# A change to a kernel

A Trainium2 kernel in raw Bass. Each change is traced through the code before it is run; then its result is given, and at the end why.

## The inputs

From the reference program:

~~~python
D_MODEL = 1024
BATCH = 1
SEQ = 1024
DEPTH = 2
DEC_BATCH = 8
DEC_SEQ = 16
PAST_LEN = 128
CHUNK = 64
Q_BLOCK = 128
ROPE_THETA = 10000.0
EPS = 1e-6
N_A = DEPTH // 2
N_B = DEPTH - N_A
A_HEADS = 8
A_HEAD_DIM = 64
A_V_DIM = 2 * A_HEAD_DIM
A_QK = 2 * A_HEADS * A_HEAD_DIM
A_WIDTH = A_HEADS * A_V_DIM
A_IN = 2 * A_QK + 2 * A_WIDTH
B_HEADS = 8
B_NOPE = 128
B_ROPE = 64
B_V = 128
B_WIDTH = B_HEADS * B_V
KV_LORA = 256
Q_LORA = 384
B_IN = Q_LORA + B_WIDTH
MLA_SCALE = (B_NOPE + B_ROPE) ** -0.5
kernel_name = 'yoco_diffattn_mla_stream_step'
_drawn_inputs = setup_inputs
def setup_inputs(seed: int = 0) -> dict:
    key = jax.random.key(seed)
    ks = jax.random.split(key, 24)
    nrm = lambda k, shape, scale: jax.random.normal(k, shape, jnp.float32) * scale
    gain = lambda k, shape: 1.0 + 0.02 * jax.random.normal(k, shape, jnp.float32)
    return {
        'x_prompt': nrm(ks[0], (BATCH, SEQ, D_MODEL), 1.0),
        'x_sample': nrm(ks[1], (DEC_BATCH, DEC_SEQ, D_MODEL), 1.0),
        'cache_k_a': nrm(ks[2], (N_A, DEC_BATCH, PAST_LEN, 2 * A_HEADS, A_HEAD_DIM), 1.0),
        'cache_v_a': nrm(ks[3], (N_A, DEC_BATCH, PAST_LEN, A_HEADS, A_V_DIM), 1.0),
        'cache_ckv': nrm(ks[4], (DEC_BATCH, PAST_LEN, KV_LORA), 1.0),
        'cache_kpe': nrm(ks[5], (DEC_BATCH, PAST_LEN, B_ROPE), 1.0),
        'norm_a': gain(ks[6], (N_A, D_MODEL)),
        'w_in_a': nrm(ks[7], (N_A, D_MODEL, A_IN), D_MODEL ** -0.5),
        'lam_a': nrm(ks[8], (N_A, 4, A_HEAD_DIM), 0.1),
        'subln_a': gain(ks[9], (N_A, A_V_DIM)),
        'w_out_a': nrm(ks[10], (N_A, A_WIDTH, D_MODEL), A_WIDTH ** -0.5),
        'norm_kv': gain(ks[11], (D_MODEL,)),
        'w_dkv': nrm(ks[12], (D_MODEL, KV_LORA + B_ROPE), D_MODEL ** -0.5),
        'norm_ckv': gain(ks[13], (KV_LORA,)),
        'w_ukv': nrm(ks[14], (KV_LORA, B_HEADS * (B_NOPE + B_V)), KV_LORA ** -0.5),
        'norm_b': gain(ks[15], (N_B, D_MODEL)),
        'w_in_b': nrm(ks[16], (N_B, D_MODEL, B_IN), D_MODEL ** -0.5),
        'norm_cq': gain(ks[17], (N_B, Q_LORA)),
        'w_uq': nrm(ks[18], (N_B, Q_LORA, B_HEADS * (B_NOPE + B_ROPE)), Q_LORA ** -0.5),
        'w_out_b': nrm(ks[19], (N_B, B_WIDTH, D_MODEL), B_WIDTH ** -0.5),
        'norm_f': gain(ks[20], (D_MODEL,)),
    }
def setup_inputs(seed=0):
    import zlib
    import numpy as np
    out = dict(_drawn_inputs(seed))
    spreads = {}
    factors = {'norm_a': 2.735,
     'subln_a': 5.778,
     'norm_kv': 2.782,
     'norm_ckv': 2.692,
     'norm_b': 8.0,
     'norm_cq': 8.0,
     'norm_f': 2.942}
    for name, (base, spread) in spreads.items():
        noise = np.random.default_rng([zlib.crc32(name.encode()), seed]).standard_normal(out[name].shape)
        drawn = base * np.exp(spread * noise) if base else spread * noise
        out[name] = __import__('jax').numpy.asarray(drawn.astype(out[name].dtype))
    for name, factor in factors.items():
        out[name] = (out[name] * factor).astype(out[name].dtype)
    return out
~~~

## The kernel

This version passes the check below. Parts that the changes do not touch are left out, as marked.

~~~python
from contextlib import ExitStack
import concourse.bass as bass
from concourse import mybir
F32 = mybir.dt.float32
F32R = mybir.dt.float32r
BF16 = mybir.dt.bfloat16
ALU = mybir.AluOpType
ACT = mybir.ActivationFunctionType
AX = mybir.AxisListType
P = 128
D = 1024
KC = D // P
TILES = 9
TOK = TILES * P
SAMPLE = 8
SLOTS = 17
HEADS = 8
# ... lines 18 to 20 left out
B_SCALE = (128 + 64) ** -0.5
KVL, QL, ROPE = 256, 384, 64
class Waits:
    def __init__(self, ahead=()):
        self.ahead = dict(ahead)
# ... lines 26 to 32 left out
def clear(nc, sems, ahead=()):
# ... lines 34 to 44 left out
def score_chunks(tile, bank0):
    n = len(key_tiles(tile)) * P
    k0 = key_tiles(tile)[0] * P
    parts = 3 if tile == SAMPLE else (2 if n > 512 else 1)
    w = n // parts
    return [(bank0 + j, k0 + j * w, w) for j in range(parts)]
# ... lines 51 to 53 left out
def f32(ap):
    return ap.bitcast(F32)
# ... lines 56 to 63 left out
        def sb(name, shape, dt=F32):
            return ctx.enter_context(nc.sbuf_tensor(name, shape, dt))
# ... lines 66 to 78 left out
        xn_ready, turned, hi_done, lo_done = sem("n_xn_ready"), sem("n_turned"), sem("n_hi_done"), sem("n_lo_done")
# ... lines 80 to 142 left out
    NG = [len(groups(SAMPLE if s == 0 else s - 1)) for s in range(9)]
    GP = [sum(NG[:s]) for s in range(9)]
    GH = sum(NG)
    ITEMS = KC + 2
    with ExitStack() as ctx:
        def sb(name, shape, dt=F32):
            return ctx.enter_context(nc.sbuf_tensor(name, shape, dt))
# ... lines 150 to 156 left out
        wh, wl = sb("a_wh", [P, 2, KC, 512], F32R), sb("a_wl", [P, 2, KC, 512], F32R)
        raw = sb("a_raw", [P, 4, 512])
        kh, kl = sb("a_kh", [P, SLOTS * P], F32R), sb("a_kl", [P, SLOTS * P], F32R)
        v = sb("a_v", [P, SLOTS, P])
        qh, ql = sb("a_qh", [P, 2, P], F32R), sb("a_ql", [P, 2, P], F32R)
# ... lines 162 to 166 left out
        gate = sb("a_gate", [P, 3, P])
        og = sb("a_og", [P, 2, P])
# ... lines 169 to 175 left out
        nmax = sb("a_nmax", [P, 2])
        sums, rinv, ratio = sb("a_sums", [P, 2, 2]), sb("a_rinv", [P, 2, 2]), sb("a_ratio", [P, 1])
# ... lines 178 to 180 left out
        sc = ps("a_sc", [P, 4, 512])
        tr = ps("a_tr", [P, 512])
        ops = ps("a_o", [P, 512])
        o_ps = ops[:, 0:P]
# ... lines 185 to 189 left out
        o_stored = [sem(f"a_o_stored{j}") for j in range(2)]
# ... lines 191 to 196 left out
        s_done, max_done, exp_done = sem("a_s_done"), sem("a_max_done"), sem("a_exp_done")
        inv_done, ratio_done, a_ready = sem("a_inv_done"), sem("a_ratio_done"), sem("a_a_ready")
        a_turned, aT_copied, pv_done = sem("a_a_turned"), sem("a_aT_copied"), sem("a_pv_done")
        squared, cchain, coef_ready, og_ready = sem("a_squared"), sem("a_cchain"), sem("a_coef_ready"), sem("a_og_ready")
        ahead = [(s, 1) for s in (pv_done, og_ready, proj_done, aT_copied, a_turned, qk_turned, a_ready)]
        ahead += [(s, 16) for s in k_stored + v_stored + o_stored]
        wait = Waits((s.name, n) for s, n in ahead)
        clear(nc, sems, ahead)
        block = ctx.enter_context(nc.Block())
        def tile_of(c):
            return SAMPLE if c % 9 == 0 else c % 9 - 1
        def gbase(c):
            return GH * (c // 9) + GP[c % 9]
# ... lines 210 to 213 left out
        def run_steps(eng, step, prologue=None):
# ... lines 215 to 291 left out
            def scores(i, m, mp):
                t = tile_of(m)
                if mp == 0:
                    wait(pe, qk_lo, i, 18, m + 1)
                    wait(pe, exp_done, i, 36, 2 * m)
                    if t == SAMPLE:
                        wait(pe, w_split, i, 2 * ITEMS, ITEMS * (m // 9 + 1))
                elif t == SAMPLE:
                    wait(pe, exp_done, i, 36, 2 * m + 1)
                for j, (bank, k0, n) in enumerate(score_chunks(t, 2 * mp if t != SAMPLE else 0)):
                    out = sc[:, bank, 0:n]
                    pe.matmul(out, qh[:, mp, :], kh[:, k0:k0 + n], start=True, stop=False)
                    pe.matmul(out, qh[:, mp, :], kl[:, k0:k0 + n], start=False, stop=False)
                    if t == SAMPLE:
                        r0 = k0 - SAMPLE * P
                        pe.matmul(out, consts["mask_q"][:, P:2 * P], consts["mask_k"][:, 64 + r0:64 + r0 + n],
                                  start=False, stop=False)
                    elif k0 + n == (t + 1) * P:
                        pe.matmul(sc[:, bank, n - 64:n], consts["mask_q"][:, 0:P], consts["mask_k"][:, 0:64],
                                  start=False, stop=False)
                    last = pe.matmul(out, ql[:, mp, :], kh[:, k0:k0 + n], start=False, stop=True)
                last.then_inc(s_done, 1)
            def turn_a(i, m, g):
                grp = groups(tile_of(m))
                if g >= len(grp):
                    return
                if g == 0:
                    wait(pe, a_ready, i, 18, m + 1)
                    if not (isinstance(i, int) and 18 * i + m + 2 > 72):
                        wait(pe, qk_lo, i, 18, m + 2)
                else:
                    wait(pe, aT_copied, i, 2 * GH, gbase(m) + g)
                for j in range(len(grp[g])):
                    c0 = (4 * g + j) * P
                    last = pe.transpose(tr[:, j * P:(j + 1) * P], p0[:, m % 2, c0:c0 + P], ident)
                last.then_inc(a_turned, 1)
            def values(i, m, g):
                t = tile_of(m)
                grp = groups(t)
                if g >= len(grp):
                    return
                if g == 0:
                    wait(pe, og_ready, i, 18, m)
                    if t == SAMPLE:
                        wait(pe, vc_loaded, i, 32, 16 * (m // 9 + 1))
                wait(pe, aT_copied, i, 2 * GH, gbase(m) + g + 1)
                for j, slot in enumerate(grp[g]):
                    n = 4 * g + j
                    last = pe.matmul(o_ps, aT[:, n, :], v[:, slot, :], start=(n == 0), stop=(n == len(key_tiles(t)) - 1))
                last.then_inc(pv_done, 1)
# ... lines 342 to 390 left out
            def copy_aT(i, m, g):
                grp = groups(tile_of(m))
                if g >= len(grp):
                    return
                n = len(grp[g])
                wait(act, a_turned, i, 2 * GH, gbase(m) + g + 1)
                wait(act, pv_done, i, 2 * GH, gbase(m))
                act.activation(aT[:, 4 * g:4 * g + n, :], tr[:, 0:n * P].rearrange("p (k n) -> p k n", k=n),
                               ACT.Copy).then_inc(aT_copied, 1)
# ... lines 400 to 566 left out
def project_b(nc, dram, xT, cqT, consts, ident):
# ... lines 568 to 572 left out
    with ExitStack() as ctx:
        def sb(n, shape, dt=F32):
            return ctx.enter_context(nc.sbuf_tensor(f"p_{n}", shape, dt))
# ... lines 576 to 579 left out
        wh, wl = sb("wh", [P, 2, KC, 384], F32R), sb("wl", [P, 2, KC, 384], F32R)
        raw = sb("raw", [P, 4, 384])
# ... lines 582 to 590 left out
        gate = sb("gate", [P, 2, 384])
        pj = ctx.enter_context(nc.psum_tensor("p_pj", [P, 2, 512], F32))
        tr = ctx.enter_context(nc.psum_tensor("p_tr", [P, 2, 512], F32))
# ... lines 594 to 601 left out
        turned, t_hi, t_lo = sem("turned"), sem("t_hi"), sem("t_lo")
# ... lines 603 to 605 left out
        def items_in(n):
            ch, t = n // TILES, n % TILES
            return [KC * (ch + 1) + t] if ch + 1 < len(CHUNKS) and t < KC else []
        @block.sync
        def _(sp):
            def load_item(j):
                ch, k = j // KC, j % KC
# ... lines 613 to 621 left out
            for n in range(STEPS + 1):
# ... lines 623 to 625 left out
                if n >= 1:
# ... lines 627 to 634 left out
                    elif kind == "g":
                        q = m - 2 * TILES
                        h0, nh = 3 * (q // TILES), CHUNKS[m // TILES][1] // P
# ... lines 638 to 644 left out
        def _(pe):
            for n in range(STEPS + 2):
                if n < STEPS:
                    ch, t = n // TILES, n % TILES
# ... lines 649 to 651 left out
                    for k in range(KC):
                        if t == 0:
                            pe.wait_ge(w_split, KC * ch + k + 1)
                        tok = (slice(None), k, slice(t * P, (t + 1) * P))
                        last = matmul3(pe, pj[:, n % 2, 0:w], (xTh[tok], xTl[tok]),
# ... lines 657 to 659 left out
                if TILES <= m < 2 * TILES:
# ... lines 661 to 664 left out
                    for k in range(3):
                        last = pe.transpose(tr[:, t % 2, k * P:(k + 1) * P], cqn[:, t % 2, k * P:(k + 1) * P], ident)
# ... lines 667 to 670 left out
        def _(act):
            def split(j):
                ch, k = j // KC, j % KC
# ... lines 674 to 677 left out
                act.activation(wh[:, ch % 2, k, 0:w], raw[:, j % 4, 0:w], ACT.Copy,
                               scale=gains[:, min(ch, 1), k:k + 1]).then_inc(hi_split, 1)
# ... lines 680 to 682 left out
            for n in range(STEPS + 3):
                m = n - 1
                if 0 <= m < 2 * TILES:
# ... lines 686 to 691 left out
                    act.activation(junk[:, 0:w], pj[:, m % 2, 0:w], ACT.Square, scale=w ** -0.5,
                                   accum_out=ssq[:, m:m + 1]).then_inc(squared, 1)
# ... lines 694 to 707 left out
        def _(dve):
            def split(j):
                ch, k = j // KC, j % KC
# ... lines 711 to 779 left out
def keys_and_rotary_queries(nc, dram, cqT, ckvT, kr, ident, consts):
    cqTh, cqTl = cqT
    ckvTh, ckvTl = ckvT
    with ExitStack() as ctx:
        def sb(n, shape, dt=F32):
            return ctx.enter_context(nc.sbuf_tensor(f"r_{n}", shape, dt))
# ... lines 786 to 790 left out
        wh, wl = sb("wh", [P, 3, 512], F32R), sb("wl", [P, 3, 512], F32R)
        gcq = sb("gcq", [P, 3])
# ... lines 793 to 799 left out
        pj = ctx.enter_context(nc.psum_tensor("r_pj", [P, 2, 512], F32))
        trk = ctx.enter_context(nc.psum_tensor("r_trk", [P, 2, 512], F32))
        trq = ctx.enter_context(nc.psum_tensor("r_trq", [P, 4, 512], F32))
        w_loaded, cache_loaded = sem("w_loaded"), sem("cache_loaded")
        k_loaded = [sem(f"k_loaded{j}") for j in range(2)]
        q_stored = [sem(f"q_stored{j}") for j in range(2)]
        w_hi, w_lo, c_hi, c_lo = sem("w_hi"), sem("w_lo"), sem("c_hi"), sem("c_lo")
# ... lines 807 to 812 left out
        def _(sp):
# ... lines 814 to 819 left out
            sp.dma_start(cs[:].rearrange("p t n -> p (t n)"), dram["cs"]).then_inc(w_loaded, 16)
            sp.dma_start(gcq[:], dram["norm_cq"]).then_inc(w_loaded, 16)
            sp.dma_start(wraw[:], dram["w_uqr"].rearrange("(k p) n -> p k n", p=P)).then_inc(w_loaded, 16)
# ... lines 823 to 825 left out
            for t in range(TILES):
# ... lines 827 to 829 left out
                sp.dma_start(dram["qr"].rearrange("(h p) t -> p h t", h=HEADS)[:, :, t * P:(t + 1) * P],
# ... lines 831 to 834 left out
        def _(pe):
            for n in range(TILES + 1):
                if n < TILES:
                    t = n
                    pe.wait_ge(w_lo, 3)
                    if t >= 2:
                        pe.wait_ge(rope_mul, t - 1)
                    for k in range(3):
                        tok = (slice(None), k, slice(t * P, (t + 1) * P))
                        last = matmul3(pe, pj[:, t % 2, :], (cqTh[tok], cqTl[tok]), (wh[:, k, :], wl[:, k, :]), k == 0, k == 2)
                    last.then_inc(proj_done, 1)
# ... lines 846 to 850 left out
                    for k in range(2):
                        last = pe.transpose(trk[:, t % 2, (2 + k) * P:(3 + k) * P], f32(kdup[:, t % 2, k, :]), ident)
                    last.then_inc(k_turned, 1)
                if n >= 1:
# ... lines 855 to 858 left out
                    for h in range(HEADS):
                        last = pe.transpose(trq[:, 2 * (t % 2) + h // 4, (h % 4) * P:(h % 4 + 1) * P],
                                            f32(stack[:, t % 2, h, :]), ident)
                        if h % 4 == 3:
                            last.then_inc(q_turned, 1)
        @block.scalar
        def _(act):
            act.wait_ge(w_loaded, 48)
            for k in range(3):
                act.activation(wh[:, k, :], wraw[:, k, :], ACT.Copy, scale=gcq[:, k:k + 1]).then_inc(w_hi, 1)
            for n in range(TILES + 2):
                if n < TILES:
# ... lines 871 to 874 left out
                    act.activation(kdup[:, t % 2, 0, :].rearrange("p (a n) -> p a n", a=2),
                                   kpe[:, t % 2, :].unsqueeze(1).to_broadcast([P, 2, ROPE]), ACT.Copy).then_inc(k_hi, 1)
                if n == 1:
                    act.wait_ge(cache_loaded, 16)
                    act.activation(ckvTh[:, :, 9 * P:SLOTS * P], cache[:, 0:2, :], ACT.Copy).then_inc(c_hi, 1)
                    act.activation(kr[:, 0, 9 * P:SLOTS * P], cache[:, 2, :], ACT.Copy).then_inc(c_hi, 1)
                if 1 <= n <= TILES:
# ... lines 882 to 884 left out
                    act.activation(ckvTh[:, :, at], trk[:, t % 2, 0:KVL].rearrange("p (k n) -> p k n", k=2), ACT.Copy)
                    act.activation(kr[:, :, at], trk[:, t % 2, KVL:512].rearrange("p (k n) -> p k n", k=2),
                                   ACT.Copy).then_inc(kt_hi, 1)
# ... lines 888 to 890 left out
                    act.activation(stack[:, t % 2, :, 0:ROPE], roped[:].rearrange("p (h n) -> p h n", h=HEADS), ACT.Copy,
                                   scale=B_SCALE).then_inc(q_hi, 1)
                if n >= 2:
# ... lines 894 to 896 left out
                    for j in range(2):
                        act.wait_ge(q_turned, 2 * t + j + 1)
                        act.activation(qstage[:, t % 2, 4 * j:4 * j + 4, :],
                                       trq[:, 2 * (t % 2) + j, :].rearrange("p (h n) -> p h n", h=4), ACT.Copy).then_inc(q_copied, 1)
        @block.vector
        def _(dve):
            dve.wait_ge(w_loaded, 48)
            for k in range(3):
                dve.wait_ge(w_hi, k + 1)
                dve.scalar_tensor_tensor(out=wl[:, k, :], in0=wraw[:, k, :], scalar=gcq[:, k:k + 1], in1=f32(wh[:, k, :]),
                                         op0=ALU.mult, op1=ALU.subtract).then_inc(w_lo, 1)
            for n in range(TILES + 1):
                if n < TILES:
                    t = n
                    dve.wait_ge(k_hi, t + 1)
                    dve.tensor_tensor(kdup[:, t % 2, 1, :].rearrange("p (a n) -> p a n", a=2),
                                      kpe[:, t % 2, :].unsqueeze(1).to_broadcast([P, 2, ROPE]),
                                      f32(kdup[:, t % 2, 0, :]).rearrange("p (a n) -> p a n", a=2), ALU.subtract).then_inc(k_lo, 1)
# ... lines 915 to 919 left out
                    dve.tensor_tensor(xcos[:].rearrange("p (b n) -> p b n", n=32), x, cos, ALU.mult)
                    x = pj[:, t % 2, :].rearrange("p (b n) -> p b n", n=64)
                    sin = cs[:, t, 32:96].unsqueeze(1).to_broadcast([P, 8, 64])
                    dve.tensor_tensor(xsin[:].rearrange("p (b n) -> p b n", n=64), x, sin, ALU.mult).then_inc(rope_mul, 1)
                if n == 1:
                    dve.wait_ge(c_hi, 2)
                    dve.tensor_tensor(ckvTl[:, :, 9 * P:SLOTS * P], cache[:, 0:2, :], f32(ckvTh[:, :, 9 * P:SLOTS * P]),
                                      ALU.subtract)
                    dve.tensor_tensor(kr[:, 1, 9 * P:SLOTS * P], cache[:, 2, :], f32(kr[:, 0, 9 * P:SLOTS * P]),
                                      ALU.subtract).then_inc(c_lo, 1)
                if n >= 1:
# ... lines 931 to 933 left out
                    dve.tensor_tensor(ckvTl[:, :, at], trk[:, t % 2, 0:KVL].rearrange("p (k n) -> p k n", k=2),
                                      f32(ckvTh[:, :, at]), ALU.subtract).then_inc(kt_lo, 1)
                    dve.wait_ge(q_hi, t + 1)
                    dve.scalar_tensor_tensor(out=stack[:, t % 2, :, ROPE:P], in0=roped[:].rearrange("p (h n) -> p h n", h=HEADS),
                                             scalar=B_SCALE, in1=f32(stack[:, t % 2, :, 0:ROPE]),
                                             op0=ALU.mult, op1=ALU.subtract).then_inc(q_lo, 1)
        @block.gpsimd
        def _(pool):
            for t in range(TILES):
                pool.wait_ge(rope_mul, t + 1)
                if t >= 1:
                    pool.wait_ge(q_lo, t)
                r, a, b = (z[:].rearrange("p (b h n) -> p b h n", h=2, n=32) for z in (roped, xcos, xsin))
                pool.tensor_tensor(r[:, :, 0, :], a[:, :, 0, :], b[:, :, 1, :], ALU.add)
                pool.tensor_tensor(r[:, :, 1, :], a[:, :, 1, :], b[:, :, 0, :], ALU.add).then_inc(rope_done, 1)
def layer_b_heads(nc, dram, cqT, ckvT, kr, ident, consts):
    NG = [len(groups(SAMPLE if s == 0 else s - 1)) for s in range(9)]
    GP = [sum(NG[:s]) for s in range(9)]
    GH = sum(NG)
# ... lines 953 to 959 stand in the diff
        def sb(n, shape, dt=F32):
            return ctx.enter_context(nc.sbuf_tensor(f"b_{n}", shape, dt))
        sems = []
        def sem(n):
            sems.append(ctx.enter_context(nc.semaphore(f"b_{n}")))
            return sems[-1]
# ... lines 966 to 973 stand in the diff
        p = sb("p", [P, 2, 9 * P])
        aT = sb("aT", [P, 9, P])
        og = sb("og", [P, 2, P])
        nmax, sums, rinv = sb("nmax", [P, 2]), sb("sums", [P, 2]), sb("rinv", [P, 2])
        sc = ctx.enter_context(nc.psum_tensor("b_sc", [P, 4, 512], F32))
        work = ctx.enter_context(nc.psum_tensor("b_work", [P, 3, 512], F32))
        ops = ctx.enter_context(nc.psum_tensor("b_o", [P, 512], F32))
        o_ps = ops[:, 0:P]
        gcq_loaded, w_loaded = sem("gcq_loaded"), sem("w_loaded")
        qr_loaded = [sem(f"qr_loaded{j}") for j in range(2)]
        o_stored = [sem(f"o_stored{j}") for j in range(2)]
        w_hi, w_lo, filled, hi_done, unit_read = sem("w_hi"), sem("w_lo"), sem("filled"), sem("hi_done"), sem("unit_read")
# ... lines 986 to 1044 stand in the diff
                    for k in range(2):
# ... lines 1046 to 1057 stand in the diff
                        last = matmul3(pe, bank[:, 0:n], (wh[:, 4 + k, cols], wl[:, 4 + k, cols]),
                                       (cqTh[:, k, at], cqTl[:, k, at]), k == 0, k == 2)
                last.then_inc(filled, 1)
            def scores(i, u):
# ... lines 1062 to 1077 stand in the diff
                                  start=False, stop=False)
                    elif k0 + n == (t + 1) * P:
                        pe.matmul(sc[:, bank, n - 64:n], consts["mask_q"][:, 0:P], consts["mask_k"][:, 0:64],
                                  start=False, stop=False)
                    pe.matmul(out, qr[:, hh, tok], kr[:, 0, keys], start=False, stop=False)
                    last = pe.matmul(out, qr[:, hh, tok], kr[:, 1, keys], start=False, stop=True)
                last.then_inc(s_done, 1)
            def turn_a(i, u, g):
                grp = groups(tile_of(u))
                if g >= len(grp):
                    return
                if g == 0:
                    wait(pe, exp_done, i, 18, u + 1)
                bank_free(pe, i, ("a", u, g))
                for j in range(len(grp[g])):
                    c0 = (4 * g + j) * P
                    last = pe.transpose(work[:, place[("a", u, g)] % 3, j * P:(j + 1) * P], p[:, u % 2, c0:c0 + P], ident)
                last.then_inc(a_turned, 1)
            def values(i, u, g):
                t = tile_of(u)
                grp = groups(t)
                if g >= len(grp):
                    return
                if g == 0:
                    wait(pe, og_ready, i, 18, u)
                wait(pe, aT_copied, i, 2 * GH, gbase(u) + g + 1)
                for j, slot in enumerate(grp[g]):
# ... lines 1105 to 1130 stand in the diff
            act.wait_ge(gcq_loaded, 16)
            def copy_aT(i, u, g):
                grp = groups(tile_of(u))
                if g >= len(grp):
                    return
                n = len(grp[g])
                wait(act, a_turned, i, 2 * GH, gbase(u) + g + 1)
# ... lines 1138 to 1217 stand in the diff
        def sb(n, shape, dt=F32):
            return ctx.enter_context(nc.sbuf_tensor(f"{name}_{n}", shape, dt))
        sems = []
        def sem(n):
            sems.append(ctx.enter_context(nc.semaphore(f"{name}_{n}")))
            return sems[-1]
        wh, wl = sb("wh", [P, KC, D], F32R), sb("wl", [P, KC, D], F32R)
        raw = sb("raw", [P, KC, D])
        oin, x1, xn = sb("oin", [P, 2, D]), sb("x1", [P, 2, D]), sb("xn", [P, D])
        oTh, oTl = sb("oTh", [P, 2, KC, P], F32R), sb("oTl", [P, 2, KC, P], F32R)
        gt = sb("gt", [P, D]) if gain is not None else None
        ssq, ms, rms = sb("ssq", [P, TILES]), sb("ms", [P, TILES]), sb("rms", [P, TILES])
        y = ctx.enter_context(nc.psum_tensor(f"{name}_y", [P, 2, 2, 512], F32))
        tps = ctx.enter_context(nc.psum_tensor(f"{name}_tps", [P, 4, 512], F32))
        w_loaded = [sem(f"w_loaded{k}") for k in range(KC)]
# ... lines 1233 to 1236 left out
        w_hi, w_lo = sem("w_hi"), sem("w_lo")
        turned, t_hi, t_lo = sem("turned"), sem("t_hi"), sem("t_lo")
# ... lines 1239 to 1250 left out
        at = {(k, t, j): 2 * n + j for n, (k, t) in enumerate(seq) for j in range(2)}
# ... lines 1252 to 1256 left out
        def _(sp):
            def load(t):
                if t >= 2:
                    sp.wait_ge(turned, at[("o", t - 2, 1)] + 1)
                sp.dma_start(oin[:, t % 2, :].rearrange("p (h n) -> p h n", h=HEADS), o[:, t * P:(t + 1) * P, :].rearrange("h p n -> p h n")).then_inc(o_loaded[t % 2], 16)
# ... lines 1262 to 1267 left out
            for k in range(KC):
                sp.dma_start(raw[:, k, 0:D], w[k * P:(k + 1) * P, :]).then_inc(w_loaded[k], 16)
# ... lines 1270 to 1272 left out
            for t in range(TILES):
                if gain is None:
                    sp.wait_ge(added, t + 1)
                    src = x1[:, t % 2, :]
                else:
                    sp.wait_ge(xn_ready, t + 1)
                    src = xn[:]
                sp.dma_start(x_next[t * P:(t + 1) * P, :], src).then_inc(stored[t % 2], 16)
# ... lines 1281 to 1285 left out
        def _(pe):
            def turn(kind, t):
# ... lines 1288 to 1291 left out
                for j in range(2):
# ... lines 1293 to 1295 left out
                    src = oin[:, t % 2, :] if kind == "o" else xn[:]
                    for k in range(4):
                        c0 = (4 * j + k) * P
                        last = pe.transpose(tps[:, n % 4, k * P:(k + 1) * P], src[:, c0:c0 + P], ident)
                    last.then_inc(turned, 1)
            turn("o", 0)
            for t in range(TILES):
# ... lines 1303 to 1305 left out
                for k in range(KC):
# ... lines 1307 to 1310 left out
                    for j in range(2):
                        if t == 0:
                            pe.wait_ge(w_lo, 2 * k + j + 1)
                        cols = slice(512 * j, 512 * j + 512)
                        last = matmul3(pe, y[:, t % 2, j, :], (oTh[:, t % 2, k, :], oTl[:, t % 2, k, :]),
                                       (wh[:, k, cols], wl[:, k, cols]), k == 0, k == KC - 1)
                last.then_inc(y_done, 1)
# ... lines 1318 to 1320 left out
        def _(act):
            def hi(kind, t):
                for j in range(2):
                    n = at[(kind, t, j)]
                    act.wait_ge(turned, n + 1)
                    if kind == "o" and t >= 2:
                        act.wait_ge(y_done, t - 1)
                    act.activation(half(kind, t, j, 0), tps[:, n % 4, :].rearrange("p (k n) -> p k n", k=4),
                                   ACT.Copy).then_inc(t_hi, 1)
            hi("o", 0)
            for k in range(KC):
                for j in range(2):
                    cols = slice(512 * j, 512 * j + 512)
                    act.wait_ge(w_loaded[k], 16)
                    act.activation(wh[:, k, cols], raw[:, k, cols], ACT.Copy).then_inc(w_hi, 1)
            for t in range(TILES):
# ... lines 1337 to 1341 left out
                if t >= 1:
                    act.wait_ge(xn_ready, t)
                    if xT_next is not None:
                        act.wait_ge(turned, at[("x", t - 1, 1)] + 1)
                    else:
                        act.wait_ge(stored[(t - 1) % 2], 16 * ((t - 1) // 2 + 1))
                act.activation(xn[:], x1[:, t % 2, :], ACT.Square, accum_out=ssq[:, t:t + 1]).then_inc(squared, 1)
# ... lines 1349 to 1351 left out
        def _(pool):
            for t in range(TILES):
                pool.wait_ge(squared, t + 1)
                pool.tensor_scalar(ms[:, t:t + 1], ssq[:, t:t + 1], 1.0 / D, EPS, ALU.mult, ALU.add).then_inc(ms_ready, 1)
# ... lines 1356 to 1358 left out
        def _(dve):
            def lo(kind, t):
                for j in range(2):
                    n = at[(kind, t, j)]
                    dve.wait_ge(t_hi, n + 1)
                    dve.tensor_tensor(half(kind, t, j, 1), tps[:, n % 4, :].rearrange("p (k n) -> p k n", k=4),
                                      f32(half(kind, t, j, 0)), ALU.subtract).then_inc(t_lo, 1)
# ... lines 1366 to 1390 left out
def build(nc, dram):
    with ExitStack() as ctx:
        def sb(name, shape, dt=F32):
            return ctx.enter_context(nc.sbuf_tensor(name, shape, dt))
# ... lines 1395 to 1417 left out
        with ExitStack() as layer:
# ... lines 1419 to 1424 left out
            kr = layer.enter_context(nc.sbuf_tensor("kr", [P, 2, SLOTS * P], F32R))
# ... lines 1426 to 1450 left out
def kernel(x_prompt, x_sample, cache_k_a, cache_v_a, cache_ckv, cache_kpe, norm_a, w_in_a, lam_a, subln_a, w_out_a,
# ... lines 1452 to 1483 left out
    dram = {k: nc.dram_tensor(f"in_{k}", a.shape, mybir.dt.from_np(a.dtype), kind="ExternalInput").ap()
            for k, a in arrays.items()}
    outs = {"y": (TOK, D), "k": (HEADS * TOK, P), "v": (HEADS * TOK, P), "ckv": (TOK, KVL), "kpe": (TOK, ROPE)}
    for k, shape in outs.items():
        dram[k] = nc.dram_tensor(f"out_{k}", shape, F32, kind="ExternalOutput").ap()
    for k, shape in {"x1": (TOK, D), "o": (HEADS * TOK, P), "g": (HEADS * TOK, P), "qr": (HEADS * P, TOK)}.items():
        dram[k] = nc.dram_tensor(f"scratch_{k}", shape, F32, kind="Internal").ap()
# ... lines 1491 to 1500 left out
~~~

## The check

Each version is built for the chip and then run in the instruction-level simulator with its race detector on. The run must end, and the outputs must be finite and agree with the reference within bounds. A version can fail by a data race, a semaphore race, a deadlock, NaN or inf, wrong values, a read of memory that it has not written, or a refusal by the build. The simulator fills memory that was never written with NaN and refuses most reads of bytes that still belong to an earlier tile. The race detector takes semaphore waits and drains, with what follows from them, as order. Queue order serves between TensorE's matmuls and transposes, except in the row-tile case below; on another engine it does not order a compute instruction's write after an earlier compute instruction's read, whatever the distance. It also counts as data races, when nothing orders them, two engines on one PSUM bank and 32-partition quadrant, reads included; two matmuls from different row tiles of one tiling mode into one bank and quadrant; and two Pool instructions in which different Q7 cores both read or both write the same 16 partitions, the cores being counted from each operand's start partition. A wait on an engine's compute instruction covers its earlier compute instructions. Most reads of SBUF or PSUM bytes last written under another tensor's name are refused, padding included.

## Change 1, to the kernel above

~~~diff
--- before.py
+++ after.py
@@ -953,7 +953,9 @@
     WCH = 7
     KEYS = [(j * 448, 448) for j in range(4)] + [(4 * 448, SLOTS * P - 4 * 448)]
     QUERIES = [(j * 384, 384) for j in range(3)]
-    PU = SLOTS + 2 * (len(KEYS) + len(QUERIES))
+    HU = len(KEYS) + len(QUERIES)
+    PU = SLOTS + 2 * HU
+    W_ORDER = (0, 1, 4, 5, 6, 2, 3)
     cqTh, cqTl = cqT
     ckvTh, ckvTl = ckvT
     with ExitStack() as ctx:
@@ -966,8 +968,8 @@
         raw = sb("raw", [P, WCH, 256])
         wh, wl = sb("wh", [P, WCH, 256], F32R), sb("wl", [P, WCH, 256], F32R)
         gcq = sb("gcq", [P, 3])
-        kh, kl = sb("kh", [P, SLOTS * P], F32R), sb("kl", [P, SLOTS * P], F32R)
-        qh, ql = sb("qh", [P, TOK], F32R), sb("ql", [P, TOK], F32R)
+        kh, kl = sb("kh", [P, 2, SLOTS * P], F32R), sb("kl", [P, 2, SLOTS * P], F32R)
+        qh, ql = sb("qh", [P, 2, TOK], F32R), sb("ql", [P, 2, TOK], F32R)
         v = sb("v", [P, SLOTS, 2, P])
         qr = sb("qr", [P, 2, TOK], F32R)
         gate = sb("gate", [P, 2, TILES, P])
@@ -986,59 +988,74 @@
         s_done, max_done, exp_done, a_turned, aT_copied, pv_done = (sem(n) for n in
             ("s_done", "max_done", "exp_done", "a_turned", "aT_copied", "pv_done"))
         inv_done, og_ready = sem("inv_done"), sem("og_ready")
-        ahead = [(s, 1) for s in (unit_read, exp_done, a_turned, aT_copied, pv_done, og_ready, s_done)]
+        ahead = [(exp_done, 2)] + [(s, 1) for s in (unit_read, a_turned, aT_copied, pv_done, og_ready, s_done)]
         ahead += [(s, 16) for s in o_stored]
         wait = Waits((s.name, n) for s, n in ahead)
         clear(nc, sems, ahead)
         block = ctx.enter_context(nc.Block())
+        kq = {hh: [("k", hh, j) for j in range(len(KEYS))] + [("q", hh, j) for j in range(len(QUERIES))] for hh in range(2)}
+        filler = {u: kq[1][u] for u in range(HU)} | {u: kq[0][u - 10] for u in range(10, 10 + HU - 1)} | {18: kq[0][-1]}
         order = [("v", s) for s in range(SLOTS)]
-        for hh in range(2):
-            order += [("k", hh, j) for j in range(len(KEYS))] + [("q", hh, j) for j in range(len(QUERIES))]
-            order += [("a", 9 * hh + s, g) for s in range(9) for g in range(NG[s])]
+        for u in range(19):
+            turned = [("a", u - 1, g) for g in range(NG[(u - 1) % 9])] if u >= 1 else []
+            unit_here = [filler[u]] if u in filler else []
+            order += unit_here + turned if u == 18 else turned + unit_here
         assert len(order) % 3 == 0
         place = {w: n for n, w in enumerate(order)}
-        units = [w for w in order if w[0] != "a"]
-        unit_at = {w: n for n, w in enumerate(units)}
+        unit_at = {w: n for n, w in enumerate(w for w in order if w[0] != "a")}
+        split_in = {9: (0, 1), 10: (2,), 11: (3,), 12: (4,), 13: (5,), 14: (6,)}
+        def wait_unit(eng, sem, i, w):
+            wait(eng, sem, i, PU, HU + unit_at[w] + 1)
+        def wait_hi(eng, i, w):
+            wait(eng, hi_done, i, 2 * HU, 2 * HU + kq[0].index(w) + 1 if w[1] == 0 else HU + kq[1].index(w) + 1)
         def tile_of(u):
             return SAMPLE if u % 9 == 0 else u % 9 - 1
         def gbase(u):
             return GH * (u // 9) + GP[u % 9]
         def bank0(u):
-            s = u % 9
-            return 0 if s % 2 == 0 else (3 if s == 1 else 2)
+            return 1 if u % 9 == 0 else (0 if u % 2 == (u // 9 + 1) % 2 else 2)
         def bank_free(pe, i, w):
             n = place[w] - 3
-            back = -1 if n < 0 else 0
-            last = order[n % len(order)]
+            while n >= 0 and isinstance(i, int) and order[n] in kq[0]:
+                n -= 3
+            if n < 0:
+                return
+            last = order[n]
             if last[0] == "a":
-                wait(pe, aT_copied, i, 2 * GH, 2 * GH * back + gbase(last[1]) + last[2] + 1) if back == 0 else \
-                    wait(pe, pv_done, i, 2 * GH, 0)
+                wait(pe, aT_copied, i, 2 * GH, gbase(last[1]) + last[2] + 1)
             else:
-                wait(pe, unit_read, i, PU, PU * back + unit_at[last] + 1)
+                wait_unit(pe, unit_read, i, last)
         def rounds(eng, body):
-            with eng.Fori(0, HEADS // 2) as i:
-                body(i)
+            with eng.Fori(0, HEADS // 2 - 1) as i:
+                body(i, False)
+            body(HEADS // 2 - 1, True)
         @block.sync
         def _(sp):
+            def load_weights(i):
+                sp.dma_start(raw[:].rearrange("p k n -> p (k n)"), dram["w_uk"][bass.ds(i * P, P), :]).then_inc(w_loaded, 16)
+            def load_head(i, hh):
+                sp.dma_start(f32(qr[:, hh, :]), dram["qr"][bass.ds(i * (2 * P) + hh * P, P), :]).then_inc(qr_loaded[hh], 16)
+                sp.dma_start(gate[:, hh, :, :], dram["g"][bass.ds(i * (2 * TOK) + hh * TOK, TOK), :]
+                             .rearrange("(t p) n -> p t n", p=P)).then_inc(qr_loaded[hh], 16)
             sp.dma_start(gcq[:], dram["norm_cq"]).then_inc(gcq_loaded, 16)
-            def body(i):
-                wrows = bass.ds(i * P, P)
-                sp.dma_start(raw[:].rearrange("p k n -> p (k n)"), dram["w_uk"][wrows, :]).then_inc(w_loaded, 16)
-                for hh in range(2):
-                    sp.dma_start(f32(qr[:, hh, :]), dram["qr"][bass.ds(i * (2 * P) + hh * P, P), :]).then_inc(qr_loaded[hh], 16)
-                    sp.dma_start(gate[:, hh, :, :], dram["g"][bass.ds(i * (2 * TOK) + hh * TOK, TOK), :]
-                                 .rearrange("(t p) n -> p t n", p=P)).then_inc(qr_loaded[hh], 16)
+            load_weights(0)
+            for hh in range(2):
+                load_head(0, hh)
+            def body(i, last):
                 for u in range(18):
                     wait(sp, og_ready, i, 18, u + 1)
                     rows = bass.ds(i * (2 * TOK) + (TOK * (u // 9) + tile_of(u) * P), P)
                     sp.dma_start(dram["o"][rows, :], og[:, u % 2, :]).then_inc(o_stored[u % 2], 16)
+                    if u == 0 and not last:
+                        load_weights(i + 1)
+                    if u % 9 == 8 and not last:
+                        load_head(i + 1, u // 9)
             rounds(sp, body)
             for s in o_stored:
                 wait(sp, s, 1, 16 * 36, 0)
         @block.tensor
         def _(pe):
             def unit(i, w):
-                bank_free(pe, i, w)
                 bank = work[:, place[w] % 3, :]
                 if w[0] == "v":
                     at = slice(w[1] * P, (w[1] + 1) * P)
@@ -1046,12 +1063,16 @@
                         last = matmul3(pe, bank[:, 0:256], (ckvTh[:, k, at], ckvTl[:, k, at]),
                                        (wh[:, 2 + k, :], wl[:, 2 + k, :]), k == 0, k == 1)
                 elif w[0] == "k":
+                    if w[1:] == (0, 0):
+                        wait(pe, w_lo, i, WCH, WCH + 2)
                     at, n = slice(KEYS[w[2]][0], sum(KEYS[w[2]])), KEYS[w[2]][1]
                     cols = slice(w[1] * P, (w[1] + 1) * P)
                     for k in range(2):
                         last = matmul3(pe, bank[:, 0:n], (wh[:, k, cols], wl[:, k, cols]),
                                        (ckvTh[:, k, at], ckvTl[:, k, at]), k == 0, k == 1)
                 else:
+                    if w[1:] == (0, 0):
+                        wait(pe, w_lo, i, WCH, WCH + 5)
                     at, n = slice(QUERIES[w[2]][0], sum(QUERIES[w[2]])), QUERIES[w[2]][1]
                     cols = slice(w[1] * P, (w[1] + 1) * P)
                     for k in range(3):
@@ -1062,16 +1083,16 @@
                 t, hh = tile_of(u), u // 9
                 tok = slice(t * P, (t + 1) * P)
                 if u % 9 == 0:
-                    wait(pe, unit_read, i, PU, unit_at[("q", hh, len(QUERIES) - 1)] + 1)
+                    wait(pe, unit_read, i, PU, HU + hh * (SLOTS + HU))
                     wait(pe, qr_loaded[hh], i, 32, 32)
-                    wait(pe, exp_done, i, 18, u)
-                else:
-                    wait(pe, exp_done, i, 18, u - 1)
+                wait(pe, exp_done, i, 18, u - 1)
                 for bank, k0, n in score_chunks(t, bank0(u)):
+                    if t == SAMPLE and bank == 2:
+                        wait(pe, exp_done, i, 18, u)
                     out, keys = sc[:, bank, 0:n], slice(k0, k0 + n)
-                    pe.matmul(out, qh[:, tok], kh[:, keys], start=True, stop=False)
-                    pe.matmul(out, qh[:, tok], kl[:, keys], start=False, stop=False)
-                    pe.matmul(out, ql[:, tok], kh[:, keys], start=False, stop=False)
+                    pe.matmul(out, qh[:, hh, tok], kh[:, hh, keys], start=True, stop=False)
+                    pe.matmul(out, qh[:, hh, tok], kl[:, hh, keys], start=False, stop=False)
+                    pe.matmul(out, ql[:, hh, tok], kh[:, hh, keys], start=False, stop=False)
                     if t == SAMPLE:
                         r0 = k0 - SAMPLE * P
                         pe.matmul(out, consts["mask_q"][:, P:2 * P], consts["mask_k"][:, 64 + r0:64 + r0 + n],
@@ -1105,26 +1126,36 @@
                     n = 4 * g + j
                     last = pe.matmul(o_ps, aT[:, n, :], v[:, slot, u // 9, :], start=(n == 0), stop=(n == len(key_tiles(t)) - 1))
                 last.then_inc(pv_done, 1)
-            def body(i):
+            def body(i, last):
                 wait(pe, w_lo, i, WCH, WCH)
+                wait(pe, pv_done, i, 2 * GH, 0)
+                wait(pe, unit_read, i, PU, HU)
                 for s in range(SLOTS):
+                    bank_free(pe, i, ("v", s))
                     unit(i, ("v", s))
-                for hh in range(2):
-                    for j in range(len(KEYS)):
-                        unit(i, ("k", hh, j))
-                    for j in range(len(QUERIES)):
-                        unit(i, ("q", hh, j))
-                    for s in range(10):
-                        u = 9 * hh + s
-                        if s < 9:
-                            scores(i, u)
-                        if s >= 1:
-                            turn_a(i, u - 1, 0)
-                            turn_a(i, u - 1, 1)
-                            values(i, u - 1, 0)
-                            turn_a(i, u - 1, 2)
-                            values(i, u - 1, 1)
-                            values(i, u - 1, 2)
+                for u in range(19):
+                    fill = [filler[u]] if u in filler and not (last and u >= 9) else []
+                    if u < 18:
+                        scores(i, u)
+                    if u == 18:
+                        for w in fill:
+                            bank_free(pe, i, w)
+                            unit(i, w)
+                    if u >= 1:
+                        for g in range(3):
+                            turn_a(i, u - 1, g)
+                    if u < 18:
+                        for w in fill:
+                            bank_free(pe, i, w)
+                            unit(i, w)
+                    if u >= 1:
+                        for g in range(3):
+                            values(i, u - 1, g)
+            for n, w in enumerate(kq[0]):
+                before = [m for m in range(n) if place[kq[0][m]] % 3 == place[w] % 3]
+                if before:
+                    pe.wait_ge(unit_read, 1 + before[-1] + 1)
+                unit(-1, w)
             rounds(pe, body)
         @block.scalar
         def _(act):
@@ -1138,80 +1169,98 @@
                 wait(act, pv_done, i, 2 * GH, gbase(u))
                 act.activation(aT[:, 4 * g:4 * g + n, :], work[:, place[("a", u, g)] % 3, 0:n * P].rearrange("p (k n) -> p k n", k=n),
                                ACT.Copy).then_inc(aT_copied, 1)
-            def body(i):
-                act.wait_ge(w_loaded, i * 16 + 16)
-                wait(act, s_done, i, 18, 0)
-                for k in range(WCH):
-                    scale = gcq[:, k - 4:k - 3] if k >= 4 else 1.0
-                    act.activation(wh[:, k, :], raw[:, k, :], ACT.Copy, scale=scale).then_inc(w_hi, 1)
-                for hh in range(2):
-                    for w in [("k", hh, j) for j in range(len(KEYS))] + [("q", hh, j) for j in range(len(QUERIES))]:
-                        c0, n = (KEYS if w[0] == "k" else QUERIES)[w[2]]
-                        wait(act, filled, i, PU, unit_at[w] + 1)
-                        if w[0] == "k":
-                            if w[2] == 0:
-                                wait(act, s_done, i, 18, 9 * hh)
-                            act.activation(kh[:, c0:c0 + n], work[:, place[w] % 3, 0:n], ACT.Copy).then_inc(hi_done, 1)
-                        else:
-                            act.activation(qh[:, c0:c0 + n], work[:, place[w] % 3, 0:n], ACT.Copy, scale=B_SCALE).then_inc(hi_done, 1)
-                    for s in range(10):
-                        u = 9 * hh + s
-                        if s < 9:
-                            t = tile_of(u)
-                            ch = score_chunks(t, bank0(u))
-                            n = ch[0][2] * len(ch)
-                            wait(act, max_done, i, 18, u + 1)
-                            wait(act, a_turned, i, 2 * GH, gbase(u - 1) if u >= 1 else 0)
-                            act.activation(p[:, u % 2, 0:n].rearrange("p (b n) -> p b n", b=len(ch)),
-                                           sc[:, ch[0][0]:ch[0][0] + len(ch), 0:ch[0][2]], ACT.Exp,
-                                           bias=nmax[:, u % 2:u % 2 + 1], accum_out=sums[:, u % 2:u % 2 + 1]).then_inc(exp_done, 1)
-                        if s >= 1:
-                            for g in range(3):
-                                copy_aT(i, u - 1, g)
+            def split_weights(i, n):
+                k = W_ORDER[n]
+                if n == 0:
+                    wait(act, w_loaded, i, 16, 32)
+                    wait_unit(act, filled, i, kq[1][-1])
+                scale = gcq[:, k - 4:k - 3] if k >= 4 else 1.0
+                act.activation(wh[:, k, :], raw[:, k, :], ACT.Copy, scale=scale).then_inc(w_hi, 1)
+            def unit_hi(i, w):
+                c0, n = (KEYS if w[0] == "k" else QUERIES)[w[2]]
+                src = work[:, place[w] % 3, 0:n]
+                wait_unit(act, filled, i, w)
+                if w[0] == "k" and w[2] == 0:
+                    wait(act, s_done, i, 18, 0 if w[1] else 9)
+                if w[0] == "k":
+                    act.activation(kh[:, w[1], c0:c0 + n], src, ACT.Copy).then_inc(hi_done, 1)
+                else:
+                    act.activation(qh[:, w[1], c0:c0 + n], src, ACT.Copy, scale=B_SCALE).then_inc(hi_done, 1)
+            def body(i, last):
+                for u in range(19):
+                    if u >= 1:
+                        for g in range(3):
+                            copy_aT(i, u - 1, g)
+                    if u < 18:
+                        ch = score_chunks(tile_of(u), bank0(u))
+                        n = ch[0][2] * len(ch)
+                        wait(act, max_done, i, 18, u + 1)
+                        wait(act, a_turned, i, 2 * GH, gbase(u - 1) if u >= 1 else 0)
+                        act.activation(p[:, u % 2, 0:n].rearrange("p (b n) -> p b n", b=len(ch)),
+                                       sc[:, ch[0][0]:ch[0][0] + len(ch), 0:ch[0][2]], ACT.Exp,
+                                       bias=nmax[:, u % 2:u % 2 + 1], accum_out=sums[:, u % 2:u % 2 + 1]).then_inc(exp_done, 1)
+                    if u in filler and not (last and u >= 9):
+                        unit_hi(i, filler[u])
+                    if not last:
+                        for n in split_in.get(u, ()):
+                            split_weights(i, n)
+            for n in range(WCH):
+                split_weights(-1, n)
+            for w in kq[0]:
+                unit_hi(-1, w)
             rounds(act, body)
         @block.vector
         def _(dve):
             dve.wait_ge(gcq_loaded, 16)
-            def body(i):
-                for k in range(WCH):
-                    wait(dve, w_hi, i, WCH, k + 1)
-                    if k >= 4:
-                        dve.scalar_tensor_tensor(out=wl[:, k, :], in0=raw[:, k, :], scalar=gcq[:, k - 4:k - 3],
-                                                 in1=f32(wh[:, k, :]), op0=ALU.mult, op1=ALU.subtract).then_inc(w_lo, 1)
-                    else:
-                        dve.tensor_tensor(wl[:, k, :], raw[:, k, :], f32(wh[:, k, :]), ALU.subtract).then_inc(w_lo, 1)
+            def split_weights(i, n):
+                k = W_ORDER[n]
+                wait(dve, w_hi, i, WCH, WCH + n + 1)
+                if k >= 4:
+                    dve.scalar_tensor_tensor(out=wl[:, k, :], in0=raw[:, k, :], scalar=gcq[:, k - 4:k - 3],
+                                             in1=f32(wh[:, k, :]), op0=ALU.mult, op1=ALU.subtract).then_inc(w_lo, 1)
+                else:
+                    dve.tensor_tensor(wl[:, k, :], raw[:, k, :], f32(wh[:, k, :]), ALU.subtract).then_inc(w_lo, 1)
+            def unit_lo(i, w):
+                c0, n = (KEYS if w[0] == "k" else QUERIES)[w[2]]
+                src = work[:, place[w] % 3, 0:n]
+                wait_hi(dve, i, w)
+                if w[0] == "k":
+                    dve.tensor_tensor(kl[:, w[1], c0:c0 + n], src, f32(kh[:, w[1], c0:c0 + n]), ALU.subtract).then_inc(unit_read, 1)
+                else:
+                    dve.scalar_tensor_tensor(out=ql[:, w[1], c0:c0 + n], in0=src, scalar=B_SCALE, in1=f32(qh[:, w[1], c0:c0 + n]),
+                                             op0=ALU.mult, op1=ALU.subtract).then_inc(unit_read, 1)
+            def body(i, last):
                 wait(dve, pv_done, i, 2 * GH, 0)
                 for s in range(SLOTS):
-                    wait(dve, filled, i, PU, unit_at[("v", s)] + 1)
+                    wait_unit(dve, filled, i, ("v", s))
                     dve.tensor_copy(v[:, s, :, :].rearrange("p h n -> p (h n)"), work[:, place[("v", s)] % 3, 0:256]).then_inc(unit_read, 1)
-                for hh in range(2):
-                    for w in [("k", hh, j) for j in range(len(KEYS))] + [("q", hh, j) for j in range(len(QUERIES))]:
-                        c0, n = (KEYS if w[0] == "k" else QUERIES)[w[2]]
-                        src = work[:, place[w] % 3, 0:n]
-                        nh = hh * (len(KEYS) + len(QUERIES)) + (w[2] if w[0] == "k" else len(KEYS) + w[2])
-                        wait(dve, hi_done, i, PU - SLOTS, nh + 1)
-                        if w[0] == "k":
-                            dve.tensor_tensor(kl[:, c0:c0 + n], src, f32(kh[:, c0:c0 + n]), ALU.subtract).then_inc(unit_read, 1)
-                        else:
-                            dve.scalar_tensor_tensor(out=ql[:, c0:c0 + n], in0=src, scalar=B_SCALE, in1=f32(qh[:, c0:c0 + n]),
-                                                     op0=ALU.mult, op1=ALU.subtract).then_inc(unit_read, 1)
-                    wait(dve, qr_loaded[hh], i, 32, 32)
-                    for s in range(10):
-                        u = 9 * hh + s
-                        if s < 9:
-                            ch = score_chunks(tile_of(u), bank0(u))
-                            wait(dve, s_done, i, 18, u + 1)
-                            dve.tensor_reduce(nmax[:, u % 2:u % 2 + 1], sc[:, ch[0][0]:ch[0][0] + len(ch), 0:ch[0][2]], AX.XY,
-                                              ALU.max, negate=True).then_inc(max_done, 1)
-                        if s >= 1:
-                            m = u - 1
-                            wait(dve, exp_done, i, 18, m + 1)
-                            dve.reciprocal(rinv[:, m % 2:m % 2 + 1], sums[:, m % 2:m % 2 + 1]).then_inc(inv_done, 1)
-                            wait(dve, inv_done, i, 18, m + 1)
-                            wait(dve, pv_done, i, 2 * GH, gbase(m) + NG[m % 9])
-                            wait(dve, o_stored[m % 2], i, 144, 16 * (m // 2))
-                            dve.scalar_tensor_tensor(out=og[:, m % 2, :], in0=o_ps, scalar=rinv[:, m % 2:m % 2 + 1],
-                                                     in1=gate[:, hh, tile_of(m), :], op0=ALU.mult, op1=ALU.mult).then_inc(og_ready, 1)
+                for u in range(19):
+                    if u < 18:
+                        ch = score_chunks(tile_of(u), bank0(u))
+                        wait(dve, s_done, i, 18, u + 1)
+                        dve.tensor_reduce(nmax[:, u % 2:u % 2 + 1], sc[:, ch[0][0]:ch[0][0] + len(ch), 0:ch[0][2]], AX.XY,
+                                          ALU.max, negate=True).then_inc(max_done, 1)
+                    if u >= 1:
+                        m = u - 1
+                        wait(dve, exp_done, i, 18, m + 1)
+                        dve.reciprocal(rinv[:, m % 2:m % 2 + 1], sums[:, m % 2:m % 2 + 1]).then_inc(inv_done, 1)
+                    if u in filler and not (last and u >= 9):
+                        unit_lo(i, filler[u])
+                    if not last:
+                        for n in split_in.get(u, ()):
+                            split_weights(i, n)
+                    if u >= 1:
+                        if m % 9 == 0:
+                            wait(dve, qr_loaded[m // 9], i, 32, 32)
+                        wait(dve, inv_done, i, 18, m + 1)
+                        wait(dve, pv_done, i, 2 * GH, gbase(m) + NG[m % 9])
+                        wait(dve, o_stored[m % 2], i, 144, 16 * (m // 2))
+                        dve.scalar_tensor_tensor(out=og[:, m % 2, :], in0=o_ps, scalar=rinv[:, m % 2:m % 2 + 1],
+                                                 in1=gate[:, m // 9, tile_of(m), :], op0=ALU.mult, op1=ALU.mult).then_inc(og_ready, 1)
+            for n in range(WCH):
+                split_weights(-1, n)
+            for w in kq[0]:
+                unit_lo(-1, w)
             rounds(dve, body)
 def out_projection(nc, dram, name, o, x, w, x_next, xT_next, gain, ident, consts):
     with ExitStack() as ctx:
~~~

### Trace

1. Hunks in order.
   - Constants: `HU`, `PU`, `W_ORDER`.
   - `kh, kl, qh, ql` gain a head axis of 2 in SBUF.
   - `exp_done` starts 2 ahead. There are a new `order`, `filler`, `split_in`, `wait_unit`, `wait_hi`, `bank0` and `bank_free`. `rounds` becomes three looped trips plus a peeled fourth.
   - SP loads round i+1 ahead into `raw`, `qr`, `gate`.
   - PE gains `w_lo` waits in `unit`, new score waits, a merged 19-step body and a prologue for head 0.
   - ACT and DVE follow the same 19 steps, with weight splits inside.

2. Counts. `KEYS` has 4+1 entries and `QUERIES` 3, so HU = 8 and PU = 17+16 = 33. Key tiles are taken as 9 for the sample and t+1 otherwise (the helper is left out), in groups of four: NG = 3,1,1,1,1,2,2,2,2 and GH = 15. `order` has 33+30 = 63 entries, which `len(order) % 3 == 0` accepts. Filler: u 0..7 hold head 1's units, u 10..16 seven of head 0's, u 18 the eighth. Places: v 0..16, k1.0 17, a0 18..20, k1.1 21, ..., q1.2 35, a9 40..42, k0.0 43, ..., q0.1 57, a16 58,59, q0.2 60, a17 61,62. PE issues in that order, the fill before the turns at u = 18 included.

3. Semaphore arithmetic. The prologue makes 8 fills and each looped round 17+8+8 = 33. `wait_unit` for k0.0 at i = -1 gives -33+8+25+1 = 1; for v0 at i = 0 it gives 9; for q1.2 it gives 33. `wait_hi` gives 1 in the prologue, 9 for head 1 in round 0 and 17 for the next k0.0. `w_hi` gives n+1 in the prologue, then 7+n+1. All match the producers. In the last round head 0's units are skipped on PE, ACT and DVE by the same test `last and u >= 9`.

4. Do negative targets break the build? `wait(act, s_done, i, 18, 9)` at i = -1 asks -9 plus 1 ahead, and `wait_unit(act, filled, -1, ...)` asks 0. Both are logically satisfied already; how `Waits` treats them is in lines left out. The looped `exp_done` at u = 0 asks -1+2 = 1, which is why it starts 2 ahead.

5. Space grows by 2·2176·4 + 2·1152·4 = 26624 B. Layer B's own tensors: raw 7168, wh/wl 14336, kh/kl 34816, qh/ql 18432, v 17408, qr 9216, gate 9216, p 9216, aT 4608, og 1024, small 36; sum 125476. If cqT (27648) and ckvT (34816) are F32 pairs, with kr 17408 the total is 205348, and about 208 KiB, as the Trainium skill's SBUF page gives it, leaves about 7,500 B for constants. Those are left out. The first `out_projection` has 135168 B of large tensors and apparently a 73728 B `xT_next` beside it, 208896 in all, so the passing constants should be under 4 KiB. It appears to fit by over 3 KiB.

6. Score banks. u = 0: 1,2,3; u = 1: 0; u = 2: 2; u = 5: 0,1; u = 8: 2,3; u = 9: 1,2,3; u = 10: 0; u = 11: 2; u = 17: 2,3. The wait u-1 means exp(u-2) is complete. For u = 9 that frees bank 1 from u = 7; bank 2 additionally waits `exp_done` 9, covering u = 8, and bank 3 follows it. For u = 10, bank 0 is clear of 1..3. Next round's u = 0 takes bank 1 after exp(16) and bank 2 after exp(17). No reader shares a bank with a writer: `exp_done` follows `max_done`, so DVE's read is covered too.

7. Work banks. `bank_free` looks at place-3, the previous holder of that bank. k1.0 (17) waits v14; a0,2 (20) waits k1.0's `unit_read`; k0.0 (43) waits a9,0; a11 (46) waits k0.0. ACT's read of a unit precedes DVE's through `hi_done`, so `unit_read` covers both. v0..v2 return without a wait, but the body has waited `pv_done` 30i and `unit_read` 33i+8, so every older copy is finished. In the last round a13 (50) skips k0.2 (47) and lands on a10 (44). Prologue banks are 1,0,2,1,0,0,0,0, and `1 + before[-1] + 1` includes the one ahead.

8. Can `values(0)` read `v` early, now that the first scores wait only for 8 units? `turn_a(0, 1)` sits at place 19 and waits v16's `unit_read`. All turns precede `values(0, 0)`, and DVE writes v in order. It closes there.

9. Operand buffers. Next-round kh[0] is written at u = 10 after `s_done` 9, so head 0's scores have read it; later k and q units follow on ACT's queue behind that wait. Head 1 waits `s_done` for the full previous round. DVE's kl and ql follow `hi_done`. Scores wait 33i+8 and 33i+33, the exact ends of the two heads' units.

10. Weights. Split n = 0 waits q1.2's `filled`, so every v and head-1 matmul is done before wh or wl changes. k0.0 needs chunks 0,1 (`WCH + 2`), q0.0 chunks 4..6 (`WCH + 5`); these are split first. `raw` is reloaded after `og_ready` 1 of the round, past both engines' reads, because DVE's splits waited `w_hi`. `qr` and `gate` are reloaded after og(8) or og(17), past their last scores and gate read. `w_loaded` asks 16, then 32. The two DMAs on one `qr_loaded` are awaited together at 32.

11. Write-after-read on DVE: recip(m) overwrites what og(m-2) read from `rinv`. DVE's previous step waited `pv_done` of values(m-1), and PE had waited `og_ready` m-1 before those. `sums` is protected by `max_done`, and `nmax` by `s_done` with its exp wait. `p` needs `a_turned` of u-2; aT needs `pv_done` gbase(u). `og` keeps its `o_stored` wait.

12. Deadlock. At step 9: scores(9) needs exp(8), from ACT step 8; turn_a(8) follows; copy_aT(8) needs values(7), which needs og(6), DVE step 7. exp(9) needs reduce(9), issued first in DVE's step. DVE's split then needs ACT's split, placed after exp(9). At step 10, k0.0 needs two splits from step 9 and copy_aT(9,0), placed ahead of exp(10). At step 18 PE fills q0.2 then turns; ACT copies then handles q0.2; DVE waits for it before og(17), which values(17) does not need. No cycle appears.

13. Nothing found fails. The riskiest new access is `values(0)` on `v`, closed by the bank wait of `turn_a(0, 1)`. Remaining doubt is in the left-out `Waits` and constants. Forecast: the version should pass.

Verdict before the run: it passes the check (chance of passing: 86 in 100).

### Result

The version passed the check.

## Why change 1 passed

A near version deadlocked:

~~~text
DeadlockException: Deadlock detected!
simulate(): machine quiescent with 9 timeline(s) still parked — deadlock:
  The program has branches, so an instruction said to be still to come may never run.
  Core 0: PE is stuck at I-12583 (Matmult, kernel.py:1112): b_unit_read (Sem238) is 133 and must be >= 134. Everything found on this core that adds to it has run; DVE I-13828 (TensorScalarPtr, kernel.py:1227) is the last in program order.
[cut]
~~~

From that version to this one:

~~~diff
--- before.py
+++ after.py
@@ -1016,7 +1016,10 @@
             return 1 if u % 9 == 0 else (0 if u % 2 == (u // 9 + 1) % 2 else 2)
         def bank_free(pe, i, w):
-            if place[w] < 3:
+            n = place[w] - 3
+            while n >= 0 and isinstance(i, int) and order[n] in kq[0]:
+                n -= 3
+            if n < 0:
                 return
-            last = order[place[w] - 3]
+            last = order[n]
             if last[0] == "a":
                 wait(pe, aT_copied, i, 2 * GH, gbase(last[1]) + last[2] + 1)
~~~

The easiest place to break was the peeled last round. `fill = [filler[u]] if u in filler and not (last and u >= 9) else []` drops head 0's eight units there, yet `order` still lists them as bank holders. The passing `bank_free` steps past them with `while n >= 0 and isinstance(i, int) and order[n] in kq[0]`, so each turn waits on the last holder that really ran in that bank.

The near version took `order[place[w] - 3]` as it stood. In round 3 the turn of u = 11 (place 46) finds k0.0 (place 43) and asks `unit_read` for 99 + 8 + 25 + 1 = 133, plus the one ahead: 134. The increments are 8 from the prologue, 3 × 33 and 25 in the last round: 132, plus one ahead: 133. The message prints just these two numbers and says that everything found that adds has run.

With the loop, place 46 goes on to 40, the first copy of u = 9, whose `aT_copied` does come. Places 48, 50 and 52 skip likewise, to 42, 44 and 46. The deciding rule, that a wait needs increments that are really issued, comes from the code and the message. That the blocked matmul is the turn of u = 11 follows from the message: counted through the hunks, its `kernel.py:1112` is the `pe.transpose` line of `turn_a` in the near version, and a target of 134 fits only k0.0 of round 3, whose bank passes next to place 46.

On a chip. No chip run of this version is shown, and a pass in the simulator leaves that open.

The trace in hindsight. The forecast was right. Step 7 decided it: its last-round case, place 50 skipping 47 to land on 44, is the line that the near version lacked, and step 3 noted that all three engines drop the same units. Step 13 ranked the `v` read as riskiest instead; that read is indeed closed by place 19 waiting on place 16. Step 12 found no cycle but did not rerun the last round. The places, semaphore counts, banks and byte sums recount as written. Steps 2, 4 and 5 rested partly on left-out lines (the key-tile helper, `Waits`, the constants); the pass settles those doubts for the build and the simulator.

To carry over. When a peeled last trip skips work, recompute every wait whose target comes from a static order listing that work, and compare each with the increments that this trip really issues.
